# A change to a kernel

A Trainium2 kernel in raw Bass. Each change is traced through the code before it is run; then its result is given, and at the end why.

## The inputs

From the reference program:

~~~python
D_MODEL = 1024
BATCH = 1
SEQ = 512
DEPTH = 2
N_MIXERS = 4
EXPAND = 2
D_INNER = EXPAND * D_MODEL
EPS = 1e-6
SSD_HEAD_DIM = 64
SSD_HEADS = D_INNER // SSD_HEAD_DIM
SSD_GROUPS = 8
SSD_HPG = SSD_HEADS // SSD_GROUPS
SSD_STATE = 128
SSD_CONV = 5
SSD_CHUNK = 128
SSD_CONV_DIM = D_INNER + 2 * SSD_GROUPS * SSD_STATE
SSD_PROJ = D_INNER + SSD_CONV_DIM + 2 * SSD_HEADS
GLA_HEADS = 4
GLA_DK = D_MODEL // 2 // GLA_HEADS
GLA_DV = D_INNER // GLA_HEADS
GLA_RANK = 16
GLA_NORMALIZER = 16.0
GLA_CHUNK = 64
GLA_QK = GLA_HEADS * GLA_DK
GLA_PROJ = 2 * GLA_QK + 2 * D_INNER + 2 * GLA_RANK
HY_ORDER = 2
HY_SHORT = 3
HY_EMB = 33
HY_BANDS = (HY_EMB - 1) // 2
HY_FFN = 64
HY_INNER = 2
HY_FAST_PCT = 0.3
HY_SLOW_PCT = 1.5
HY_TARGET = 1e-2
HY_PROJ = (HY_ORDER + 2) * D_INNER
HY_FILT = 2 * HY_ORDER * D_INNER
ML_HEADS = 4
ML_DH = D_INNER // ML_HEADS
ML_DK = ML_DH // 2
ML_CONV = 5
ML_CHUNK = 64
ML_PROJ = 3 * D_INNER + 4 * ML_HEADS
DEPTH_2 = 1
CONV_CH = D_MODEL // 2
def setup_inputs(seed=0):
    out = dict(first_inputs(seed))
    for name, value in second_inputs(seed + 1).items():
        if name != "x":
            out[name + "_2"] = value
    return out
def setup_inputs(seed=0):
    import zlib
    import numpy as np
    out = dict(_drawn_inputs(seed))
    spreads = {}
    factors = {'ssd_d': 5.594,
     'ssd_gnorm': 3.005,
     'gla_norm': 3.199,
     'gla_b_gate': 8.0,
     'gla_onorm': 6.421,
     'norm_mix_g_2': 6.617,
     'conv_b_2': 4.364,
     'conv_ln_g_2': 7.59,
     'conv_ln_b_2': 8.0,
     'q_norm_g_2': 8.0,
     'kv_norm_g_2': 8.0,
     'norm_xattn_g_2': 8.0,
     'norm_mem_g_2': 8.0,
     'norm_mlp_g_2': 10.12,
     'final_norm_g_2': 7.969}
    for name, (base, spread) in spreads.items():
        noise = np.random.default_rng([zlib.crc32(name.encode()), seed]).standard_normal(out[name].shape)
        drawn = base * np.exp(spread * noise) if base else spread * noise
        out[name] = jnp.asarray(drawn.astype(out[name].dtype))
    for name, factor in factors.items():
        out[name] = (out[name] * factor).astype(out[name].dtype)
    return out
~~~

## The kernel

This version passes the check below. Parts that the changes do not touch are left out, as marked.

~~~python
from concourse import mybir
from contextlib import ExitStack
F32 = mybir.dt.float32
F32R = mybir.dt.float32r
I32 = mybir.dt.int32
ACT = mybir.ActivationFunctionType
ALU = mybir.AluOpType
AX = mybir.AxisListType
P = 128
T = 512
NT = T // P
D = 1024
# ... lines 13 to 16 left out
SG = 8
SH = 32
HPG = SH // SG
HD = 64
GW = SI // SG
GH = 4
# ... lines 23 to 25 left out
WS = 3
# ... lines 27 to 47 left out
def mm3(pe, out, lh, ll, rh, rl, first, last, skip=False):
# ... lines 49 to 51 left out
def spread(ap, n):
    return ap.rearrange("p (a o) -> p a o", o=1).broadcast_to([ap.shape[0], ap.shape[1], n])
# ... lines 54 to 67 left out
def w_view(c, n):
    kt, cols = c.units[n][:2]
    cut = [w[:, n % WS, 0:kt * cols].rearrange("p (k m) -> p k m", k=kt) for w in (c.w_hi, c.w_lo)]
    return cut[0], cut[1]
# ... lines 72 to 87 left out
def split_lo(c, dve, n):
# ... lines 89 to 93 left out
    dve.tensor_tensor(lo, raw_view(c, n), hi.bitcast(F32), ALU.subtract).then_inc(c.w_split, 1)
# ... lines 95 to 125 left out
def square_tile(c, act, m, final, gain=None):
# ... lines 127 to 131 left out
    if gain:
        act.activation(c.sq[:, n % 2, :], c.h[:, m, :], ACT.Square, scale=gain(m)).then_inc(c.square_ready, 1)
# ... lines 134 to 159 left out
def scale_tile(c, act, nx, m, final):
    act.wait_ge(*final)
    act.activation(c.uh[:, m, :], c.h[:, m, :], ACT.Copy, scale=nx.gain(m)).then_inc(c.v_rounded, 1)
def scale_rest(c, dve, nx, m):
    dve.wait_ge(c.v_rounded, nx.v + m + 1)
    dve.scalar_tensor_tensor(out=c.ul[:, m, :], in0=c.h[:, m, :], scalar=nx.gain(m),
                             in1=c.uh[:, m, :].bitcast(F32), op0=ALU.mult, op1=ALU.subtract).then_inc(c.v_rest, 1)
# ... lines 167 to 172 left out
def next_rough(c, act, nx):
# ... lines 174 to 176 left out
    act.activation(c.rstd, c.q[0][:, :], ACT.Ln, scale=1.0 / D, bias=c.eps[:, 0:1]).then_inc(c.rooted, 1)
    act.wait_ge(c.rooted, 2 * nx.ones + 1)
    act.activation(c.rstd, c.rstd, ACT.Exp, scale=-0.5).then_inc(c.rooted, 1)
# ... lines 180 to 187 left out
RING = 6
# ... lines 189 to 214 left out
def ssd_stage(nc, c, A, plan, gain):
# ... lines 216 to 222 left out
    with ExitStack() as ctx:
# ... lines 224 to 229 left out
        at_cols = sb("cum_at_cols", [P, NT, 64])
        cum_rows = nc.dram_tensor("ssd_cum_rows", (NT, SG, 2, HPG, P), F32, kind="Internal").ap()
# ... lines 232 to 234 left out
        s_v, s_a, s_t = sem("dt_dve"), sem("dt_act"), sem("dt_t")
        flat = lambda b: b[:, :, :].rearrange("p t h -> p (t h)")
        with ExitStack() as pre:
# ... lines 238 to 348 left out
            def _(act):
# ... lines 350 to 358 left out
                act.activation(rx[:, :], ssq[:, :], ACT.Ln, scale=1.0 / D, bias=c.eps[:, 0:1]).then_inc(s_rx, 1)
                act.wait_ge(s_rx, 1)
                act.activation(rx[:, :], rx[:, :], ACT.Exp, scale=-0.5).then_inc(s_rx, 1)
                act.wait_ge(s_fine, 4)
                for t in (3,):
                    act.activation(xn[:, t, :], xrow[:, t, :], ACT.Copy, scale=rx[:, t:t + 1]).then_inc(s_xn, 1)
                split_hi(c, act, first)
                act.wait_ge(s_par, 1)
                for k in range(KT):
                    act.wait_ge(s_ut, k + 1)
                    act.activation(c.uh[:, k, :], c.q[k % 4][:, :], ACT.Copy, scale=par[:, gn + k:gn + k + 1])\
# ... lines 370 to 374 left out
                act.activation(raw[:, :], bank(c, dt_tile)[0:64, :], ACT.Identity, bias=vec[:, 0:1])\
# ... lines 376 to 379 left out
                act.activation(e[:, :], e[:, :], ACT.Exp, scale=-1.0).then_inc(s_a, 1)
# ... lines 381 to 387 left out
            def _(dve):
# ... lines 389 to 396 left out
                for k in range(KT):
                    dve.wait_ge(s_uh, k + 1)
                    dve.scalar_tensor_tensor(out=c.ul[:, k, :], in0=c.q[k % 4][:, :],
                                             scalar=par[:, gn + k:gn + k + 1], in1=c.uh[:, k, :].bitcast(F32),
                                             op0=ALU.mult, op1=ALU.subtract).then_inc(s_ul, 1)
                split_lo(c, dve, first + 1)
                dve.wait_ge(s_a, 3)
                dve.tensor_scalar(s1[:, :], e[:, :], 2.0, None, ALU.add).then_inc(s_v, 1)
                dve.wait_ge(s_v, 1)
                dve.reciprocal(s1[:, :], s1[:, :]).then_inc(s_v, 1)
                dve.wait_ge(s_v, 2)
                dve.tensor_tensor(s1[:, :], s1[:, :], e[:, :], ALU.mult).then_inc(s_v, 1)
                dve.wait_ge(s_v, 3)
                dve.tensor_tensor(s2[:, :], s1[:, :], s1[:, :], ALU.mult).then_inc(s_v, 1)
                dve.wait_ge(s_v, 4)
                dve.tensor_scalar(ser[:, :], s2[:, :], 1.0 / 15, None, ALU.mult).then_inc(s_v, 1)
                for j, d in enumerate((13, 11, 9, 7, 5, 3)):
                    dve.wait_ge(s_v, 5 + j)
                    dve.scalar_tensor_tensor(out=ser[:, :], in0=ser[:, :], scalar=1.0 / d, in1=s2[:, :],
                                             op0=ALU.add, op1=ALU.mult).then_inc(s_v, 1)
                    if j == 2:
                        split_lo(c, dve, first + 2)
                dve.wait_ge(s_v, 11)
# ... lines 420 to 430 left out
                dve.tensor_tensor_scan(cum[0:32, :], go[0:32, :], la[0:32, :], 0.0, ALU.mult, ALU.add)\
                   .then_inc(s_v, 1)
                dve.tensor_tensor_scan(cum[32:64, ::-1], go[32:64, ::-1], la[32:64, ::-1], 0.0, ALU.mult,
                                       ALU.add).then_inc(s_v, 1)
# ... lines 435 to 449 left out
        mb = lambda n, s, d=F32: main.enter_context(nc.sbuf_tensor("ssd_" + n, s, d))
# ... lines 451 to 455 left out
        t1, t2 = work[:, 0, :], work[:, 1, :]
        xw = mb("xw", [P, 2, 3, GW])
        bt = mb("b_tok", [P, T])
        cbm = mb("cb", [P, 2, T])
        steps = mb("cum_steps", [P, RING, 2, HPG, P])
        mm = mb("m", [P, 2, HPG, P])
        st = mb("state", [P, 3, 2 * GW])
        ex = mb("exp_cum", [P, 4, T])
        y = mb("y", [P, 2, T])
        parts = mb("state_parts", [P, 2 * (T - P)])
        rstd = parts[:, 0:T]
        s_fin = sem("y_complete")
        s_cw = sem("cum_rows_written")
        s_bl = [sem(f"cum_steps_loaded{r}") for r in range(RING)]
        s_el = sem("exp_cum_loaded")
# ... lines 471 to 491 stand in the diff
            return (2 * g, 2 * g + 1, 2 * SG + g, 3 * SG + g)[j]
        def tap(k, ct):
            col = at["ssd_conv_w"] + k * 32 + ct
            return par[:, col:col + 1]
        def conv_out(g, j):
            return xt[:, g % 2, j, :] if j < 2 else bct[:, 0, :] if j == 2 else cmat(g)
        def cmat(g):
            return bct[:, 1 + g % 2, :]
        def head(cols, d, t, g):
            return cols[:, t, 32 * d + HPG * g:32 * d + HPG * (g + 1)]
        def unit_in(i, k):
            return plan.get((i, k))
        def before(i, k):
            return (i, k - 1) if k else (i - 1, NU - 1)
        def tile_of(i, k):
# ... lines 507 to 509 left out
        def _(sp):
            def load_steps(j):
                t, g = j % NT, j // NT
                if j >= RING:
                    sp.wait_ge(s_m, 3 * (j - RING + 1))
                rows = cum_rows[t, g, :, :, :].rearrange("d h l -> (d h l)")
                sp.dma_start(steps[:, j % RING, :, :, :].rearrange("p d h l -> p (d h l)"),
                             rows.rearrange("(o m) -> o m", o=1).broadcast_to([P, 2 * HPG * P]))\
                  .then_inc(s_bl[j % RING], 16)
# ... lines 519 to 528 left out
            for j in range(RING, NT * SG):
                i, k = (j - RING) // NT + 1, (j - RING) % NT + 3
# ... lines 531 to 533 left out
            for n in range(first, end + 3):
                if n == first + 5:
                    sp.wait_ge(s_v, 13)
# ... lines 537 to 543 left out
                if first + 5 <= n < first + 5 + RING:
# ... lines 545 to 548 left out
                for j in after.get(n, ()):
                    if j > 0:
                        load_steps(j)
                    else:
                        load_exponents(-j)
            c.load_gate_weights(sp)
            load_unit(c, sp, end + 3)
        @part.gpsimd
        def _(pool):
            pool.wait_ge(s_go, 3)
            pool.wait_ge(s_ut, KT)
            def complete(g, p):
                base = 6 * g + 3 * p
                for d, a in ((0, slice(P, T)), (1, slice(0, T - P))):
                    pool.wait_ge(s_asm, base + 2 + d)
                    if d:
                        pool.wait_ge(s_fin, base + 1)
                    pool.tensor_tensor(y[:, p, a], y[:, p, a], parts[:, d * (T - P):(d + 1) * (T - P)],
                                       ALU.add).then_inc(s_fin, 1)
# ... lines 568 to 577 stand in the diff
                    pool.tensor_tensor(flat_steps[0], flat_steps[0], flat_steps[1], ALU.add).then_inc(s_join, 1)
                if g not in G:
                    continue
                if k == 7:
                    complete(g, 0)
                if 2 <= k <= 5:
                    t = k - 2
                    pool.wait_ge(s_cbm, 2 * g + 2)
                    if g or t:
                        pool.wait_ge(s_m, 3 * (4 * g + t) - 1)
# ... lines 588 to 593 stand in the diff
        def _(pe):
            def y_intra(g, t):
                pe.wait_ge(s_m, 3 * (4 * g + t + 1))
                if t == 0:
                    pe.wait_ge(s_xp, 3 * g + 3)
                    pe.wait_ge(s_xw, 4 * g + 4)
                for p in range(2):
                    for h in range(2):
                        a = slice(HD * h, HD * (h + 1))
                        last = pe.matmul(q[p][a, t * P:(t + 1) * P], xp[:, t, p, a], mm[:, t % 2, 2 * p + h, :],
                                         start=True, stop=True, skip_group_check=True)
                last.then_inc(s_y, 1)
            def contributions(g, j):
                if j == 0:
                    pe.wait_ge(s_xw, 4 * g + 4)
                    pe.wait_ge(s_xp, 3 * g + 3)
                if j == 1:
                    pe.wait_ge(s_cbm, 2 * g + 2)
# ... lines 612 to 614 left out
                for d, t in ((0, j), (1, NT - 1 - j)):
                    b = slice(t * P, (t + 1) * P)
                    jj = j if d == 0 else 2 - j
                    last = pe.matmul(dst[:, d * GW:(d + 1) * GW], bt[:, b], xw[:, d, jj, :], start=True, stop=True)
# ... lines 619 to 633 left out
            for i, k in slots:
# ... lines 635 to 642 left out
                if (i, k) == (0, 4):
                    pe.wait_ge(s_v, 13)
# ... lines 645 to 650 left out
                if (i, k) == (0, 5):
                    pe.wait_ge(s_v, 15)
                    pe.matmul(q[0][:, 0:NT * 64], c.ones[:, :], flat(lac), start=True, stop=True).then_inc(s_t, 1)
                if k == 1 and f in G:
# ... lines 655 to 658 left out
                if g not in G:
                    continue
                if k == 0:
                    pe.wait_ge(s_silu, g + 1)
                    if g == 0:
                        pe.wait_ge(s_v, 17)
# ... lines 665 to 675 left out
                    last.then_inc(s_tx, 1)
# ... lines 677 to 679 left out
                    last.then_inc(s_cb, 1)
# ... lines 681 to 692 left out
        def _(act):
            act.wait_ge(s_par, 2)
            for i, k in slots:
                g, f = i - 1, i - 2
                pi, pk = before(i, k)
                if (pi, pk) in plan and pk in CONV:
# ... lines 699 to 701 left out
                    if cj == 2 and pi:
                        act.wait_ge(s_cb, pi)
# ... lines 704 to 707 left out
                    act.activation(conv_out(pi, cj), bank(c, t)[:, :], ACT.Identity, scale=tap(2, ct),
                                   bias=par[:, at["ssd_conv_b"] + ct:at["ssd_conv_b"] + ct + 1])\
                       .then_inc(s_center, 1)
                if (i, k) == (0, 7):
                    act.wait_ge(s_v, 17)
                    act.activation(cumc[:, :, :], cumc[:, :, :], ACT.Exp).then_inc(s_a, 1)
                    act.activation(flat(et), q[0][:, 0:NT * 64], ACT.Exp).then_inc(s_a, 1)
                if pk in (0, 1) and pi - 1 in G:
# ... lines 716 to 728 left out
                if k in (2, 5) and g in G:
# ... lines 730 to 732 left out
                if k == 1 and g in G:
                    act.wait_ge(s_tx, g + 1)
                    if g:
                        act.wait_ge(s_y, 4 * g)
                    for b in range(2):
                        src = q[b][:, :].rearrange("p (t j m) -> p t j m", t=2, j=2)
                        act.activation(xp[:, 2 * b:2 * b + 2, :, :], src, ACT.Copy).then_inc(s_xp, 1)
                    if g:
                        act.wait_ge(s_con, 3 * g)
                    act.activation(bt[:, :], q[2][:, :], ACT.Copy).then_inc(s_xp, 1)
                if k == 1 and f in G:
                    act.wait_ge(s_fin, 6 * f + 6)
                    act.wait_ge(s_y, 4 * f + 4)
                    for p in range(2):
                        act.activation(squares[:, p, :], y[:, p, :], ACT.Square).then_inc(s_sq, 1)
                if k == 2 and f in G:
                    act.wait_ge(s_nrm, f + 1)
                    act.activation(rstd, q[4][:, :], ACT.Ln, scale=1.0 / GW, bias=c.eps[:, 0:1])\
                       .then_inc(s_rs, 1)
                    act.wait_ge(s_rs, 2 * f + 1)
                    act.activation(rstd, rstd, ACT.Exp, scale=-0.5).then_inc(s_rs, 1)
                if k == 3 and f in G:
                    act.wait_ge(s_yn, 2 * f + 2)
                    if f:
                        act.wait_ge(c.tile_done, c.tiles_before[plan[SSD_AT[f - 1, 1]] + 1])
# ... lines 758 to 771 stand in the diff
                    act.activation(steps[:, r, 0, :, :], steps[:, r, 0, :, :], ACT.Exp, scale=-1.0).then_inc(s_decay, 1)
                if k == 7:
                    if i in G:
                        for j in CONV:
                            act.wait_ge(*free_value(c, tile_of(i, j)))
                        act.activation(xt[:, i % 2, :, :], xt[:, i % 2, :, :], ACT.Silu)
                        both = bct[:, 0:2 + i % 2:1 + i % 2, :]
                        act.activation(both, both, ACT.Silu).then_inc(s_silu, 1)
                    if g in G:
                        act.wait_ge(*free_value(c, tile_of(i, 1)))
                        act.activation(zs[:, g % 2, :, :], zs[:, g % 2, :, :], ACT.Silu).then_inc(s_zsilu, 1)
                    if i < NI - 1:
                        act.preload_act_table_set(LN_EXP)
            next_rough(c, act, nx)
        @part.vector
        def _(dve):
# ... lines 788 to 798 left out
            def assemble(g, p):
# ... lines 800 to 807 left out
                col = at["ssd_d"] + 2 * g + p
                dve.scalar_tensor_tensor(out=y[:, p, :], in0=xt[:, g % 2, p, :], scalar=par[:, col:col + 1],
# ... lines 810 to 814 left out
            for i, k in slots:
                g, f = i - 1, i - 2
                pi, pk = before(i, k)
                if (pi, pk) in plan and pk in CONV:
                    cj = CONV[pk]
                    t, ct = tile_of(pi, pk), conv_tile(pi, cj)
                    dve.wait_ge(s_center, 4 * pi + cj + 1)
                    dst, src = conv_out(pi, cj), bank(c, t)
                    for tp, last in ((0, 0), (1, 0), (3, 0), (4, 1)):
# ... lines 824 to 830 left out
                        else:
                            ins.then_inc(s_tap, 1)
                            taps[0] += 1
                            dve.wait_ge(s_tap, taps[0])
                if (i, k) == (0, 5):
                    dve.wait_ge(s_t, 1)
                    dve.tensor_copy(flat(dtc), q[1][:, 0:NT * 64]).then_inc(s_v, 1)
                    dve.tensor_copy(flat(lac), q[2][:, 0:NT * 64]).then_inc(s_v, 1)
                    dve.tensor_copy(flat(at_cols), q[3][:, 0:NT * 64]).then_inc(s_v, 1)
                if (i, k) == (0, 6):
                    dve.wait_ge(s_t, 2)
                    dve.wait_ge(s_v, 16)
                    dve.tensor_tensor(flat(cumc), q[0][:, 0:NT * 64], flat(at_cols), ALU.subtract).then_inc(s_v, 1)
                if (i, k) == (0, 7):
                    dve.wait_ge(s_a, 5)
                    dve.tensor_tensor(flat(wc), flat(dtc), flat(cumc), ALU.mult).then_inc(s_v, 1)
# ... lines 847 to 860 left out
                if k == 3 and f in G:
                    dve.wait_ge(s_yh, f + 1)
                    dve.tensor_tensor(yl[:, :, :], y[:, :, :], yh[:, :, :].bitcast(F32), ALU.subtract)\
                       .then_inc(s_yl, 1)
                if k == 0 and f in G and i < NI - 1:
                    assemble(f, 1)
                if k == 1 and g in G:
                    if g:
                        dve.wait_ge(s_t2, 4 * g)
                    else:
                        dve.wait_ge(s_v, 18)
                    dve.wait_ge(s_cb, g + 1)
                    for d, mask in ((0, c.ge), (1, c.le)):
                        dve.tensor_tensor(cbm[:, d, :].rearrange("p (t l) -> p t l", t=NT),
                                          q[3][:, :].rearrange("p (t l) -> p t l", t=NT),
                                          again(mask[:, :], NT), ALU.mult).then_inc(s_cbm, 1)
                    dve.wait_ge(s_xp, 3 * g + 2)
                    if g:
                        dve.wait_ge(s_con, 3 * g)
                    for d, t0, nt in ((0, 0, 2), (0, 2, 1), (1, 1, 1), (1, 2, 2)):
                        src = q[t0 // 2][:, (t0 % 2) * GW:(t0 % 2 + nt) * GW]
                        w = wc[:, t0:t0 + nt, 32 * d + HPG * g:32 * d + HPG * (g + 1)]
                        for u in range(nt):
                            ins = dve.tensor_tensor(
                                xw[:, d, t0 - d + u, :].rearrange("p (h m) -> p h m", h=HPG),
                                src[:, u * GW:(u + 1) * GW].rearrange("p (h m) -> p h m", h=HPG),
                                spread(w[:, u, :], HD), ALU.mult)
                        ins.then_inc(s_xw, 1)
                if k == 2 and f in G:
                    dve.wait_ge(s_rs, 2 * f + 2)
                    for p in range(2):
                        col = at["ssd_gnorm"] + 2 * f + p
                        dve.scalar_tensor_tensor(out=y[:, p, :], in0=y[:, p, :], scalar=par[:, col:col + 1],
                                                 in1=rstd, op0=ALU.mult, op1=ALU.mult).then_inc(s_yn, 1)
                if 2 <= k <= 5 and g in G:
                    t = k - 2
                    m = 3 * (4 * g + t)
                    v = t1.rearrange("p (h l) -> p h l", h=HPG)
                    if t == 0:
                        dve.wait_ge(s_cbm, 2 * g + 2)
                    if 4 * g + t:
                        dve.wait_ge(s_m, m)
                    dve.tensor_tensor(v, again(cbm[:, 0, t * P:(t + 1) * P], HPG),
                                      spread(head(dtc, 0, t, g), P), ALU.mult).then_inc(s_m, 1)
# ... lines 905 to 913 left out
                    dve.tensor_tensor(mm[:, t % 2, :, :].rearrange("p h l -> p (h l)"), t1,
                                      steps[:, (4 * g + t) % RING, 0, :, :].rearrange("p h l -> p (h l)"), ALU.mult)\
                       .then_inc(s_m, 1)
                if 3 <= k <= 5 and g in G:
# ... lines 918 to 923 left out
                    else:
                        dve.wait_ge(s_st, 7 * g + 3 * j - 2)
                        for d, t in ((0, j), (1, NT - 1 - j)):
                            s4 = lambda e: st[:, e, d * GW:(d + 1) * GW].rearrange("p (h m) -> p h m", h=HPG)
                            dve.tensor_tensor(s4(j), s4(j - 1), spread(head(et, d, t, g), HD), ALU.mult)\
# ... lines 929 to 932 left out
                if k == 7 and g in G:
# ... lines 934 to 941 left out
def gla_units(c, A):
    w_in, w_out = A["gla_w_in"][0], A["gla_w_out"][0]
    QK = GH * P
# ... lines 945 to 947 left out
    for i in range(GH + 1):
        for k in range(NU):
# ... lines 950 to 953 left out
            elif i < GH and (k < 6 or (i, k) in GLA_Z):
                col = (i * P if k == 0 else QK + i * P if k == 1 else
                       2 * QK + i * GV + (k - 2) * P if k < 6 else 2 * QK + SI + i * GV + GLA_Z[i, k] * P)
                add_units(c, [w_in[:, col:col + P].rearrange("(k p) m -> p k m", p=P)], 1)
# ... lines 958 to 962 left out
def gla_stage(nc, c, A, plan, gain, gains):
    par, at = c.par, c.at
    w_in = A["gla_w_in"][0]
    QK = GH * P
# ... lines 967 to 972 left out
    with ExitStack() as ctx:
# ... lines 974 to 1007 left out
        G = range(GH)
        def unit_in(i, k):
            return plan.get((i, k))
# ... lines 1011 to 1022 left out
        def z_slot(i, j):
            return next(k for k in range(NU) if GLA_Z.get((i, k)) == j)
# ... lines 1025 to 1047 left out
        def _(pe):
# ... lines 1049 to 1067 left out
            for i, k in slots:
# ... lines 1069 to 1078 left out
                if k < 2 and f in G:
# ... lines 1080 to 1087 left out
                if g not in G:
# ... lines 1089 to 1144 left out
        def _(act):
# ... lines 1146 to 1158 left out
            for i, k in slots:
# ... lines 1160 to 1163 left out
                if GLA_OUT.get((pi, pk), (0,))[0] == GH - 1:
# ... lines 1165 to 1170 left out
                if k == 0 and f in G:
# ... lines 1172 to 1178 left out
                    act.activation(rstd[:, :], ssq[:, :], ACT.Ln, scale=1.0 / GV, bias=c.eps[:, 0:1])\
                       .then_inc(s_rs, 1)
                    act.wait_ge(s_rs, 2 * f + 1)
                    act.activation(rstd[:, :], rstd[:, :], ACT.Exp, scale=-0.5).then_inc(s_rs, 1)
                    if f == 0:
                        silu(f)
                if k == 1 and g in G:
# ... lines 1186 to 1188 left out
                    for d in range(2):
                        b = par[:, at["gla_b_gate"] + 4 * d + g:at["gla_b_gate"] + 4 * d + g + 1]
                        act.activation(em[:, d, :], q[d][:, :], ACT.Abs, bias=b).then_inc(s_act, 1)
                        act.wait_ge(s_act, 6 * g + 3 * d + 1)
                        act.activation(em[:, d, :], em[:, d, :], ACT.Exp, scale=-1.0).then_inc(s_act, 1)
                        act.wait_ge(s_act, 6 * g + 3 * d + 2)
                        act.activation(em[:, d, :], em[:, d, :], ACT.Ln, bias=1.0).then_inc(s_act, 1)
                if k == 2 and g in G:
                    act.wait_ge(s_cen, 5 * g + 5)
                    act.activation(ep[:, :, :], lg[:, :, :], ACT.Exp, scale=1.0 / 16).then_inc(s_e, 1)
                    act.activation(em[:, :, :], lg[:, :, :], ACT.Exp, scale=-1.0 / 16).then_inc(s_e, 1)
                    for b in (mid, tot, dif):
                        act.activation(b[:, :, :], b[:, :, :], ACT.Exp, scale=1.0 / 16).then_inc(s_e, 1)
# ... lines 1202 to 1208 left out
                if 4 <= k <= 7 and g in G:
# ... lines 1210 to 1215 left out
                if k == 5 and g in G:
# ... lines 1217 to 1221 left out
                if k in (5, 6) and f in G and i < GH:
                    round_y(f, k - 5)
                if 8 <= k <= 13 and g in G:
# ... lines 1225 to 1230 left out
                    act.activation(con[:, :], q[4][:, :], ACT.Copy, scale=dif[:, d, t:t + 1]).then_inc(s_cs, 1)
# ... lines 1232 to 1235 left out
                    act.activation(sth[:, d, :], st[:, d, :], ACT.Copy, scale=mid[:, d, nt:nt + 1])\
# ... lines 1237 to 1242 left out
            act.activation(c.rstd, q[1][:, :], ACT.Ln, scale=1.0 / D, bias=c.eps[:, 1:2]).then_inc(c.rooted, 1)
            act.activation(c.sumsq[:, :], q[0][:, :], ACT.Ln, scale=1.0 / D, bias=c.eps[:, 0:1])\
               .then_inc(s_first, 1)
            act.wait_ge(c.rooted, 2 * nx.ones + 1)
            act.activation(c.rstd, c.rstd, ACT.Exp, scale=-0.5).then_inc(c.rooted, 1)
            act.wait_ge(s_first, 1)
            act.activation(c.sumsq[:, :], c.sumsq[:, :], ACT.Exp, scale=-0.5).then_inc(s_first, 1)
            split_hi(c, act, nx.n + 3)
        @part.vector
        def _(dve):
            def rest_y(f, half):
# ... lines 1254 to 1256 left out
                dve.tensor_tensor(lo[:, :, :], zs[:, a, :], hi[:, :, :].bitcast(F32), ALU.subtract)\
# ... lines 1258 to 1264 left out
            for i, k in slots:
# ... lines 1266 to 1305 left out
                if k == 0 and f in G:
# ... lines 1307 to 1312 left out
                if k in (1, 2) and f in G:
                    dve.wait_ge(s_ot, 2 * f + k)
                    dve.wait_ge(s_z, f + 1)
                    for j in (2 * k - 2, 2 * k - 1):
                        col = at["gla_onorm"] + j
                        dve.scalar_tensor_tensor(out=zs[:, j, :], in0=q[2 + j % 2][:, :],
                                                 scalar=par[:, col:col + 1], in1=zs[:, j, :], op0=ALU.mult,
                                                 op1=ALU.mult).then_inc(s_y, 1)
                if k == 1 and g in G:
# ... lines 1322 to 1325 left out
                    for d in range(2):
# ... lines 1327 to 1330 left out
                        dve.tensor_tensor(lg[:, d, :], lg[:, d, :], em[:, d, :], ALU.subtract).then_inc(s_lg, 1)
# ... lines 1332 to 1344 left out
                    dve.tensor_tensor(dif[:, :, :], tot[:, :, :], mid[:, :, :], ALU.subtract).then_inc(s_cen, 1)
                    for d in range(2):
                        for u in range(2):
                            a = slice(u * T // 2, (u + 1) * T // 2)
                            dve.tensor_tensor(
                                lg[:, d, a].rearrange("p (t l) -> p t l", t=2),
                                lg[:, d, a].rearrange("p (t l) -> p t l", t=2),
                                spread(mid[:, d, 2 * u:2 * u + 2], P), ALU.subtract).then_inc(s_cen, 1)
                if k == 2 and g in G:
# ... lines 1354 to 1359 left out
                if k == 3 and g in G:
                    dve.wait_ge(s_hi, 2 * g + 2)
                    for d in range(2):
                        dve.tensor_tensor(ql[:, d, :], ep[:, d, :], qh[:, d, :].bitcast(F32), ALU.subtract)\
                           .then_inc(s_lo, 1)
                        dve.tensor_tensor(kl[:, d, :], em[:, d, :], kh[:, d, :].bitcast(F32), ALU.subtract)\
# ... lines 1366 to 1368 left out
                if 4 <= k <= 7 and g in G:
# ... lines 1370 to 1372 left out
                    dve.tensor_tensor(vl[:, :, a], q[4][:, :].rearrange("p (t v) -> p t v", t=NT),
                                      vh[:, :, a].bitcast(F32), ALU.subtract).then_inc(s_vtl, 1)
                if k == 5 and g in G:
                    dve.wait_ge(s_kth, 2 * g + 2)
                    for d in range(2):
                        dve.tensor_tensor(kl[:, d, :], q[2 + d][:, :], kh[:, d, :].bitcast(F32), ALU.subtract)\
# ... lines 1379 to 1387 left out
                    if f in G:
# ... lines 1389 to 1391 left out
                    dve.tensor_tensor(atl[:, :], con[:, :], ath[:, :].bitcast(F32), ALU.subtract)\
                       .then_inc(s_atl, 1)
                if k in (5, 6) and f in G and i < GH:
                    rest_y(f, k - 5)
                if 8 <= k <= 13 and g in G:
# ... lines 1397 to 1408 left out
                    dve.scalar_tensor_tensor(out=stl[:, d, :], in0=st[:, d, :], scalar=mid[:, d, nt:nt + 1],
                                             in1=sth[:, d, :].bitcast(F32), op0=ALU.mult, op1=ALU.subtract)\
# ... lines 1411 to 1473 left out
def mix_project_stage(nc, c, A, cqh, cql, ckh, ckl, tbl, ks, z):
    par, at, q = c.par, c.at, c.q
    fine = c.refinements
    with ExitStack() as pre:
# ... lines 1478 to 1493 left out
        s_fine, s_first, s_sig, s_z, s_tap = (sem(n) for n in ("refined", "first_normed", "sigmoids", "gated", "taps"))
        c.conv_gated, c.conv_first_taps = s_z, s_tap
# ... lines 1496 to 1541 left out
        def _(act):
            for n in range(n0, n0 + 2):
                split_hi(c, act, n)
            for k in range(N + 1):
# ... lines 1546 to 1551 left out
                if k in (5, 7):
                    e = (k - 5) // 2
                    act.wait_ge(s_sum, e + 1)
                    act.activation(rs[:, e, :], q[e][:, :], ACT.Ln, scale=1.0 / (QL, KL)[e],
                                   bias=c.eps[:, 0:1]).then_inc(s_rs, 1)
                    act.wait_ge(s_rs, 2 * e + 1)
                    act.activation(rs[:, e, :], rs[:, e, :], ACT.Exp, scale=-0.5).then_inc(s_rs, 1)
# ... lines 1559 to 1576 left out
        def _(dve):
# ... lines 1578 to 1580 left out
            for k in range(N + 1):
# ... lines 1582 to 1614 left out
                if k in (5, 7):
# ... lines 1616 to 1625 left out
                    dve.tensor_tensor(lo[:, :, :], src, hi[:, :, :].bitcast(F32), ALU.subtract)\
# ... lines 1627 to 1649 left out
                if 9 <= k:
                    for n in (2 * k - 18, 2 * k - 17):
                        w, b = at["conv_w_2"] + CT * n, at["conv_b_2"]
                        if n == 0:
                            dve.wait_ge(s_jn, 1)
                            dve.wait_ge(s_z, 1)
                            dve.tensor_scalar(q[4][:, :], z[:, 0, 0:T], par[:, w:w + 1], par[:, b:b + 1],
                                              ALU.mult, ALU.add).then_inc(s_tap, 1)
                        else:
                            dve.wait_ge(s_tap, n)
                            dve.scalar_tensor_tensor(out=q[4][:, :], in0=z[:, 0, n:n + T],
                                                     scalar=par[:, w:w + 1], in1=q[4][:, :], op0=ALU.mult,
                                                     op1=ALU.add).then_inc(s_tap, 1)
    return part
def mix_attention_stage(nc, c, A, cqh, cql, ckh, ckl, tbl, ks, z, gates, acc):
# ... lines 1665 to 1667 left out
    with ExitStack() as ctx:
# ... lines 1669 to 1681 left out
        (s_tap, s_prod, s_add, s_neg, s_sc, s_mx, s_ex, s_rc, s_t, s_pt, s_pv, s_on, s_ot, s_oh, s_ol) = (
# ... lines 1683 to 1685 left out
        c.gates_ready, c.conv_taps, c.conv_last_added, c.o_rest = sem("gates"), s_tap, s_add, s_ol
# ... lines 1687 to 1786 left out
        def _(act):
# ... lines 1788 to 1801 left out
            def products(i):
                for e in range(2 * i, min(2 * i + 2, CW)):
                    w = par[:, at["conv_w_2"] + CT * e + LAST:at["conv_w_2"] + CT * e + LAST + 1]
                    src = z[:, LAST, e:e + T]
                    if e == 0:
                        act.wait_ge(c.conv_gated, CT)
                        b = par[:, at["conv_b_2"] + LAST:at["conv_b_2"] + LAST + 1]
                        act.activation(acc[:, LAST, :], src, ACT.Identity, scale=w, bias=b).then_inc(s_prod, 1)
                    else:
                        if e > 2:
                            act.wait_ge(s_add, e - 2)
                        act.activation(prod[:, e % 2, :], src, ACT.Copy, scale=w).then_inc(s_prod, 1)
# ... lines 1814 to 1828 left out
            for h in range(MH):
                split_hi(c, act, gate(2 * h) + 2)
                for r, (i, b, a) in enumerate(ROWS):
# ... lines 1832 to 1835 left out
                    act.activation(pr[:, P_ROW[i]:P_ROW[i] + P * (i + 1)], q[b][:, a:a + P * (i + 1)],
                                   ACT.Exp, bias=mx[:, i:i + 1], accum_out=sm[:, i:i + 1]).then_inc(s_ex, 1)
# ... lines 1838 to 1860 left out
        def _(dve):
            done = [0]
            def conv(n):
                for m, k in taps[done[0]:done[0] + n]:
# ... lines 1865 to 1868 left out
                    if done[0]:
                        dve.wait_ge(s_tap, done[0])
                    else:
                        dve.wait_ge(c.conv_first_taps, 12)
                    if k == 0:
                        dve.wait_ge(c.conv_gated, m + 1)
                        dve.tensor_scalar(dst, src, par[:, w:w + 1], par[:, b:b + 1], ALU.mult, ALU.add)\
                           .then_inc(s_tap, 1)
                    else:
                        dve.scalar_tensor_tensor(out=dst, in0=src, scalar=par[:, w:w + 1], in1=q[4][:, :],
                                                 op0=ALU.mult, op1=ALU.add).then_inc(s_tap, 1)
# ... lines 1880 to 1892 left out
            def normalise(h):
# ... lines 1894 to 1897 left out
                dve.tensor_tensor(rows[:, :, h * QN:(h + 1) * QN],
                                  q[3][:, 0:NT * QN].rearrange("p (t m) -> p t m", t=NT),
                                  spread(rc[:, h % 2, :], QN), ALU.mult).then_inc(s_on, 1)
# ... lines 1901 to 1937 left out
            for m in range(CT):
                dve.wait_ge(s_oh, m + 1)
                dve.tensor_tensor(c.ul[:, m, :], q[m][:, :], c.uh[:, m, :].bitcast(F32), ALU.subtract)\
                   .then_inc(s_ol, 1)
    return part
def merge_stage(nc, c, A, gates, acc, memh, meml, first_gain, gain):
    par, at, q = c.par, c.at, c.q
    with ExitStack() as ctx:
# ... lines 1946 to 2008 left out
        def _(act):
# ... lines 2010 to 2012 left out
            for k in range(N + 1):
# ... lines 2014 to 2019 left out
                if k == 1:
                    act.wait_ge(s_var, 1)
                    act.activation(rstd[:, :], q[1][:, :], ACT.Ln, scale=1.0 / CC, bias=c.eps[:, 0:1])\
                       .then_inc(s_rs, 1)
                    act.wait_ge(s_rs, 1)
                    act.activation(rstd[:, :], rstd[:, :], ACT.Exp, scale=-0.5).then_inc(s_rs, 1)
                if k == 2:
                    for m in range(CT):
                        act.wait_ge(s_n, m + 1)
                        b = at["conv_ln_b_2"] + m
                        act.activation(acc[:, m, :], acc[:, m, :], ACT.Silu, bias=par[:, b:b + 1])\
# ... lines 2031 to 2042 left out
                if k == 10:
                    act.wait_ge(s_msq, MT)
                    act.activation(mem_rstd[:, :], ms[:, :], ACT.Ln, scale=1.0 / D, bias=c.eps[:, 0:1])\
                       .then_inc(s_mrs, 1)
                    act.wait_ge(s_mrs, 1)
                    act.activation(mem_rstd[:, :], mem_rstd[:, :], ACT.Exp, scale=-0.5).then_inc(s_mrs, 1)
                if k in (13, 14):
                    for m in range(4 * (k - 13), 4 * (k - 13) + 4):
                        act.wait_ge(s_mt, m + 1)
                        g = at["norm_mem_g_2"] + m
                        act.activation(memh[:, m, :], q[m % 4][:, 0:MEM], ACT.Copy, scale=par[:, g:g + 1])\
# ... lines 2054 to 2071 left out
        def _(dve):
            for n in range(n0, n0 + 2):
                split_lo(c, dve, n)
            for k in range(N + 1):
# ... lines 2076 to 2101 left out
                if k == 2:
                    for m in range(CT):
                        dve.wait_ge(s_chi, m + 1)
                        dve.tensor_tensor(c.ul[:, CT + m, :], acc[:, m, :], c.uh[:, CT + m, :].bitcast(F32),
                                          ALU.subtract).then_inc(s_clo, 1)
                if 5 <= k <= 8:
                    for m in (2 * (k - 5), 2 * (k - 5) + 1):
                        dve.wait_ge(s_hi, m + 1)
                        dve.tensor_tensor(ml[:, m, :], gates[:, m, :], mh[:, m, :].bitcast(F32),
                                          ALU.subtract).then_inc(s_lo, 1)
# ... lines 2112 to 2117 left out
                if k in (13, 14):
                    for m in range(4 * (k - 13), 4 * (k - 13) + 4):
                        g = at["norm_mem_g_2"] + m
                        dve.wait_ge(s_mhi, m + 1)
                        dve.scalar_tensor_tensor(out=meml[:, m, :], in0=q[m % 4][:, 0:MEM],
                                                 scalar=par[:, g:g + 1], in1=memh[:, m, :].bitcast(F32),
                                                 op0=ALU.mult, op1=ALU.subtract).then_inc(s_mlo, 1)
# ... lines 2125 to 2133 left out
def mix_and_cross_stages(nc, c, A, first_gain, cross_gain, mlp_gain):
    with ExitStack() as outer:
        ob = lambda n, s, d=F32: outer.enter_context(nc.sbuf_tensor("mix_" + n, s, d))
        gates = ob("gates", [P, 16, T])
        with ExitStack() as mid:
            mb = lambda n, s, d=F32: mid.enter_context(nc.sbuf_tensor("mix_" + n, s, d))
# ... lines 2140 to 2154 left out
def cross_stage(nc, c, A, memh, meml, gain):
    q = c.q
    MT = MEM // P
    scale = float(P) ** -0.5
    with ExitStack() as ctx:
# ... lines 2160 to 2166 left out
        (s_sc, s_mx, s_ex, s_rc, s_pn, s_t, s_pth, s_ptl, s_vt, s_v, s_pv, s_oh, s_ol) = (sem(n) for n in (
# ... lines 2168 to 2185 left out
        def _(pe):
# ... lines 2187 to 2216 left out
            def outputs(h):
                pe.wait_ge(s_pth, h + 1)
                pe.wait_ge(s_ptl, h + 1)
                pe.wait_ge(s_v, h + 1)
# ... lines 2221 to 2277 left out
        def _(act):
# ... lines 2279 to 2288 left out
            def exps(h):
# ... lines 2290 to 2294 left out
                for i in range(NT):
                    act.activation(pr[:, h % 2, i, :], q[i // 2][:, i % 2 * MEM:(i % 2 + 1) * MEM], ACT.Exp,
                                   bias=mx[:, i:i + 1], accum_out=sm[:, i:i + 1]).then_inc(s_ex, 1)
# ... lines 2298 to 2344 left out
        def _(dve):
            def query_scaled(h):
                t = tile(query[h])
                dve.wait_ge(c.tile_done, t + 1)
                dve.scalar_tensor_tensor(out=qf[:, h, :], in0=bank(c, t)[:, :], scalar=scale, in1=c.rstd,
# ... lines 2350 to 2359 left out
            def normalise(h):
# ... lines 2361 to 2363 left out
                dve.tensor_tensor(pr[:, h % 2, :, :], pr[:, h % 2, :, :], spread(sm[:, :], MEM), ALU.mult)\
# ... lines 2365 to 2370 left out
            def value_rows(h):
                dve.wait_ge(s_vt, h + 1)
                dve.tensor_copy(v[:, :, h * P:(h + 1) * P], q[4][:, 0:MEM].rearrange("p (b v) -> p b v", b=MT))\
                   .then_inc(s_v, 1)
            def rest(h):
                dve.wait_ge(s_oh, h + 1)
                dve.tensor_tensor(ol[:, h, :], q[4][:, :], oh[:, h, :].bitcast(F32), ALU.subtract)\
# ... lines 2378 to 2427 left out
def mlp_stage(nc, c, A, out, gain):
# ... lines 2429 to 2432 left out
    with ExitStack() as ctx:
# ... lines 2434 to 2491 left out
        def _(act):
# ... lines 2493 to 2516 left out
            act.activation(rt[:, :], c.q[4][:, 0:NT], ACT.Ln, scale=1.0 / D, bias=c.eps[:, 0:1])\
               .then_inc(s_root, 1)
            act.wait_ge(s_root, 1)
            act.activation(rt[:, :], rt[:, :], ACT.Exp, scale=-0.5).then_inc(s_root, 1)
            act.wait_ge(s_fine, 4)
            act.wait_ge(s_tp, KT)
            for t in range(NT):
                act.activation(rows[:, t, T:D], c.q[t][:, :], ACT.Copy, scale=rt[:, t:t + 1]).then_inc(s_right, 1)
# ... lines 2525 to 2528 left out
        def _(dve):
            for n in range(n0, n0 + 2):
                split_lo(c, dve, n)
            for k in range(N + 1):
                if k and (k - 1) // KT % 2 == 0:
# ... lines 2534 to 2544 left out
                    dve.tensor_tensor(al[:, m, :], sq[:, m % 2, :], ah[:, m, :].bitcast(F32), ALU.subtract)\
# ... lines 2546 to 2567 left out
def build(nc, A, out):
# ... lines 2569 to 2571 left out
    with ExitStack() as ctx:
        sb = lambda n, s, d=F32: ctx.enter_context(nc.sbuf_tensor(n, s, d))
        sem = lambda n: ctx.enter_context(nc.semaphore(n))
# ... lines 2575 to 2635 left out
        col = lambda name: (lambda k: par[:, at[name] + k:at[name] + k + 1])
# ... lines 2637 to 2741 left out
~~~

## The check

Each version is built for the chip and then run in the instruction-level simulator with its race detector on. The run must end, and the outputs must be finite and agree with the reference within bounds. A version can fail by a data race, a semaphore race, a deadlock, NaN or inf, wrong values, a read of memory that it has not written, or a refusal by the build. The simulator fills memory that was never written with NaN and refuses most reads of bytes that still belong to an earlier tile.

## Change 1, to the kernel above

~~~diff
--- before.py
+++ after.py
@@ -471,21 +471,23 @@
         yh, yl = mb("y_hi", [P, 2, T], F32R), mb("y_lo", [P, 2, T], F32R)
         squares = mm[:, :, :, :].rearrange("p t h l -> p t (h l)")
         q = c.q
-        (s_center, s_tap, s_silu, s_zsilu, s_tx, s_cb, s_xp, s_xw, s_cbm, s_cut,
+        (s_center, s_tap, s_silu, s_zsilu, s_tx, s_cb, s_xp, s_xw, s_cbm, s_less, s_cut,
          s_join, s_decay, s_t2, s_m, s_y, s_con, s_st, s_int, s_ee, s_asm, s_sq, s_nrm,
          s_rs, s_yn, s_yh, s_yl) = (sem(n) for n in (
              "centre_tap", "taps", "conv_done", "gate_done", "transposed", "cb_products",
-             "token_copies", "xw", "cb_masked", "steps_cut",
+             "token_copies", "xw", "cb_masked", "steps_less", "steps_cut",
              "steps_joined", "decays", "backward_part", "m_parts", "y_intra", "contributions",
              "states", "y_inter", "exp_cum_ready", "assembled",
              "squared", "square_sums", "rstd_ready", "normed", "y_rounded", "y_rest"))
         G = range(SG)
         CONV = {2: 0, 3: 1, 5: 2, 6: 3}
+        LESS = {(0, 7): ((0, 0), (0, 1), (0, 2), (0, 3))}
         CUT = {(0, 7): ((0, 0), (0, 1)), (1, 0): ((0, 2), (0, 3))}
         DECAY = {(1, 0): ((0, 0), (0, 1)), (1, 1): ((0, 2), (0, 3))}
         for g in range(1, SG):
-            for t, cut, decay in ((0, (g, 3), (g, 4)), (1, (g, 4), (g, 5)), (2, (g, 5), (g, 6)),
-                                   (3, (g, 6), (g + 1, 0))):
+            for t, less, cut, decay in ((0, (g, 2), (g, 3), (g, 4)), (1, (g, 3), (g, 4), (g, 5)),
+                                        (2, (g, 4), (g, 5), (g, 6)), (3, (g, 5), (g, 6), (g + 1, 0))):
+                LESS[less] = LESS.get(less, ()) + ((g, t),)
                 CUT[cut] = CUT.get(cut, ()) + ((g, t),)
                 DECAY[decay] = DECAY.get(decay, ()) + ((g, t),)
         def conv_tile(g, j):
@@ -568,10 +570,21 @@
                 pool.wait_ge(s_fin, base + 2)
                 pool.wait_ge(s_zsilu, g + 1)
                 pool.tensor_tensor(y[:, p, :], y[:, p, :], zs[:, g % 2, p, :], ALU.mult).then_inc(s_fin, 1)
+            def less_steps(i, k):
+                for pg, t in LESS.get((i, k), ()):
+                    j = 4 * pg + t
+                    pool.wait_ge(s_bl[j % RING], 16 * (j // RING + 1))
+                    if not j:
+                        pool.wait_ge(s_v, 16)
+                    for d in range(2):
+                        pool.tensor_tensor(steps[:, j % RING, d, :, :], steps[:, j % RING, d, :, :],
+                                           spread(head(at_cols, d, t, pg), P), ALU.subtract).then_inc(s_less, 1)
             for i, k in slots:
                 g = i - 1
                 if k == 0 and i - 2 in G:
                     complete(i - 2, 1)
+                if g not in G:
+                    less_steps(i, k)
                 for pg, t in CUT.get((i, k), ()):
                     pool.wait_ge(s_cut, 4 * pg + t + 1)
                     flat_steps = [steps[:, (4 * pg + t) % RING, d, :, :].rearrange("p h l -> p (h l)") for d in range(2)]
@@ -588,6 +601,7 @@
                     pool.tensor_tensor(t2.rearrange("p (h l) -> p h l", h=HPG),
                                        again(cbm[:, 1, t * P:(t + 1) * P], HPG),
                                        spread(head(dtc, 1, t, g), P), ALU.mult).then_inc(s_t2, 1)
+                less_steps(i, k)
             c.second_mixer_set_up(pool, [(s_nrm, SG), (s_y, 4 * SG), (s_st, 7 * SG), (s_m, 12 * SG)])
             add_squares(c, pool)
         @part.tensor
@@ -758,14 +772,9 @@
                     act.activation(yh[:, :, :], y[:, :, :], ACT.Copy).then_inc(s_yh, 1)
                 for pg, t in CUT.get((i, k), ()):
                     r = (4 * pg + t) % RING
-                    act.wait_ge(s_bl[r], 16 * ((4 * pg + t) // RING + 1))
-                    act.wait_ge(s_v, 16)
-                    for d in range(2):
-                        for h in range(HPG):
-                            col = 32 * d + HPG * pg + h
-                            last = act.activation(steps[:, r, d, h, :], steps[:, r, d, h, :], ACT.Relu,
-                                                  scale=-1.0, bias=at_cols[:, t, col:col + 1])
-                    last.then_inc(s_cut, 1)
+                    act.wait_ge(s_less, 2 * (4 * pg + t + 1))
+                    act.activation(steps[:, r, :, :, :], steps[:, r, :, :, :], ACT.Relu, scale=-1.0)\
+                       .then_inc(s_cut, 1)
                 for pg, t in DECAY.get((i, k), ()):
                     act.wait_ge(s_join, 4 * pg + t + 1)
                     r = (4 * pg + t) % RING
~~~

### Trace

1. Hunks in order.
 - Names: semaphore `s_less` ("steps_less") is added.
 - Tables: a table `LESS` of slots is added, one slot ahead of `CUT` for g >= 1 and all four tiles at (0, 7) for g = 0.
 - Pool: `less_steps` subtracts `at_cols` from `steps` in place for d = 0, 1. It is called before the `CUT` loop if g is not in G, otherwise at the end of the slot.
 - Activation: the 8 small Relu instructions with a bias column, and the waits on `s_bl` and `s_v` 16, become one Relu over `steps[:, r, :, :, :]` with `scale=-1.0`, behind `s_less`.
 - No buffer, bank or shape is new.

2. Unpacking. The targets up to `s_less, s_cut` number 11: center, tap, silu, zsilu, tx, cb, xp, xw, cbm, less, cut. The strings up to "steps_cut" also number 11, with "steps_less" in tenth place. The rest is unchanged, so every name keeps its string.

3. Arithmetic. Before: Relu(-step + at). Now Pool forms step - at, and Relu(-1 * (step - at)) is Relu(at - step), the same number apart from the sign of a zero. The old column was `32 * d + HPG * pg + h` at `at_cols[:, t, ...]`. `head(at_cols, d, t, pg)` takes `cols[:, t, 32d + 4pg : 32d + 4pg + 4]`, the same four columns, and `spread(..., P)` makes [128, 4, 128], matching `steps[:, r, d, :, :]`. For (pg, t, d) = (3, 2, 1) both give columns 44 to 47 of tile 2.

4. Legality. All operands of the subtract are fp32 in SBUF, so the rule that Pool cannot access PSUM is not touched. Pool already takes a spread second input, in the `t2` product with `head(dtc, 1, t, g)`. The output equals in0 with the same pattern, so each element is read before it is replaced. The Relu covers [128, 2, 4, 128], 1024 contiguous elements of one ring slot. Scale without a bias already occurs in `act.activation(e[:, :], e[:, :], ACT.Exp, scale=-1.0)`.

5. Which slots does Pool serve, and is any `LESS` key skipped or run twice? At i = 0, g = -1 is outside G: slot (0, 7) runs j = 0, 1, 2, 3, then the joins for (0, 0) and (0, 1), then `continue`, so the tail call is not reached. Keys (g, 2) to (g, 5) for g = 1..7 fall at i = 1..7, where Pool's own g is 0..6, in G: only the tail call runs. The order is j = 0..3, 4 at (1, 2), 5 at (1, 3), 6 at (1, 4), 7 at (1, 5), 8 at (2, 2), up to 31 at (7, 5). Each j runs once, in ascending order.

6. Counts. Each j adds 2 to `s_less`, so after j it holds 2(j + 1), exactly the Activation wait: 2 for j = 0, 30 for j = 14, 64 for j = 31. Only Pool increments it, in queue order, and nothing in this stage clears it, so a value has one meaning. The wait covers both d halves before the single Relu.

7. The Activation queue lost `s_bl` and `s_v` 16. Is its read still ordered after the DMA and the column write? Pool waits `s_bl[j % RING]` at 16 * (j // RING + 1): 16 for j = 0, 48 for j = 14, 96 for j = 31, the removed values. Every increment of 16 is a full completion, and a slot's next load stands behind `s_m`, so partial counts of two loads cannot mix. The chain is DMA, Pool, Activation. `at_cols` is Vector's third copy in (0, 5): `s_v` goes 13 to 14, 15, 16, and Pool waits 16 at j = 0, ahead of all later Pool reads. The printed code after that only reads `at_cols`, and it lives in the outer `ctx`, so no later tile of this stage takes it over.

8. In the ring, who could still touch slot r when Pool writes it? `load_steps(j)` for j >= 6 waits `s_m` >= 3(j - 5), the third part of tile j - 6, whose instruction is Vector's read of `steps[..., 0]`. That read follows the decay, which follows the join, which follows the Relu. Pool's subtract comes after the new load. Next, Pool's join waits `s_cut` >= j + 1, incremented by the whole-slot Relu, so it cannot meet half of it. Tile 7 uses slot 1; tile 1 left it before load 7. Consecutive Pool instructions are no barrier between Q7 cores, but each subtract and join uses the same partitions on every operand, so no core reads another's output.

9. Can slot (0, 7) lock? Pool now waits for loads 2 and 3 there, ahead of joins (0, 0) and (0, 1). Activation in (0, 7) needs only `s_less` 4, that is loads 0 and 1, as its old `s_bl` waits did. It then reaches (1, 0), where `CUT` (0, 2), (0, 3) used to wait for loads 2 and 3 itself, before `DECAY` asks for the joins. Between those points the printed Activation lines wait on nothing of Pool's. The late joins thus need only what Activation already needed there. Loads 2 and 3 are below RING and wait for no `s_m`. SP's `s_v` 13 precedes all of this.

10. Middle slots, g = 3. Pool's tail at (3, 4) subtracts j = 14, whose load is placed by `(j - RING) // NT + 1, (j - RING) % NT + 3` = (3, 3) and waits `s_m` >= 27, the last part of tile 8. Tile 8 is Vector's slot (3, 2). Pool has issued `t2` for tiles 8, 9, 10 before that tail, so Vector is not held by it. For j = 15: tail at (3, 5), load placed at (3, 4), `s_m` 30, tile 9 at (3, 3). For j = 12: load placed at (2, 5). For j = 13: at (2, 6). Each load is placed at least one slot before its tail. The exact unit is set in left-out lines 531 to 533, which are not guessed at.

11. Cross-engine cycle in (3, 3) to (3, 6)? Activation's `CUT` at (3, 4) for j = 13 waits for Pool's tail of (3, 3). That tail follows `s_m` >= 3 * 9 - 1 = 26, the second part of tile 8 on Vector in (3, 2). Vector's third part there needs a decay of tile 8, made at (2, 4), long past. At the end, j = 31 is subtracted at (7, 5), cut at (7, 6), decayed at (8, 0). Every edge points to an earlier slot. Pool's `s_cut` wait at the start of a slot faces an Activation instruction whose `s_less` came from the previous slot's tail. No cycle forms. Activation's wait `s_fin` >= 6f + 6 at k = 1 rests on `complete(i - 2, 1)`, at the head of Pool's k = 0, before any tail.

12. Weighing. Arithmetic, columns, counts and ring reuse match. The riskiest new access is Pool's in-place subtract on a freshly loaded ring slot. It is closed by `pool.wait_ge(s_bl[j % RING], 16 * (j // RING + 1))` and, downstream, by `act.wait_ge(s_less, 2 * (4 * pg + t + 1))`. What remains is the left-out placement of SP's loads against Pool's one-slot-earlier wait, where the printed formula leaves a slot of slack. The forecast is a pass.

Verdict before the run: it passes the check (chance of passing: 88 in 100).

### Result

The version passed the check. It also gave the right result on a Trainium2 chip.

## Why change 1 passed

A near version deadlocked:

~~~text
DeadlockException: Deadlock detected!
simulate(): machine quiescent with 21 timeline(s) still parked — deadlock:
  core 0 I-10230: parked on SemWait { wait: SyncWait { sync_type: semaphore, id: 163, ant_name: Some("ssd_steps_less"), wait_mode: sem_ge_imm, wait_value: Some(6), wait_reg: None }, receive_overhead_ns: 8 }
  core 0 I-125: parked on SemWait { wait: SyncWait { sync_type: semaphore, id: 103, ant_name: Some("weights_split"), wait_mode: sem_ge_imm, wait_value: Some(9), wait_reg: None }, receive_overhead_ns: 0 }
[cut]
~~~

From that version to this one:

~~~diff
--- before.py
+++ after.py
@@ -482,5 +482,5 @@
         G = range(SG)
         CONV = {2: 0, 3: 1, 5: 2, 6: 3}
-        LESS = {(0, 7): ((0, 0), (0, 1)), (1, 0): ((0, 2), (0, 3))}
+        LESS = {(0, 7): ((0, 0), (0, 1), (0, 2), (0, 3))}
         CUT = {(0, 7): ((0, 0), (0, 1)), (1, 0): ((0, 2), (0, 3))}
         DECAY = {(1, 0): ((0, 0), (0, 1)), (1, 1): ((0, 2), (0, 3))}
~~~

The weak place is the order of Pool's own queue. A slot with `g` in `G` runs the `CUT` loop first, with `pool.wait_ge(s_cut, 4 * pg + t + 1)`, and `less_steps` only at its end. A tile listed in `LESS` and `CUT` for the same such slot makes Pool wait for Activation's Relu, while the Relu waits for a subtract queued behind Pool's wait.

The near version did this at (1, 0) with tiles (0, 2) and (0, 3). Pool would wait `s_cut` >= 3. Activation, for tile 2, waits `act.wait_ge(s_less, 2 * (4 * pg + t + 1))`, that is 6. The message shows a wait parked on `ssd_steps_less` for 6. Pool's own parked line is not in the shown text, so its part is read from the code. The parked `weights_split` wait for 9 is likely a consequence.

Here `LESS = {(0, 7): ((0, 0), (0, 1), (0, 2), (0, 3))}` puts all four subtracts in a slot where `g` is -1. There `if g not in G:` calls `less_steps` ahead of the joins, so `s_less` can reach 8 before Pool reaches (1, 0). For `g` >= 1 each subtract lies one slot before its cut. The deciding rule, that a wait blocks what follows it on its queue, is seen in the code order and the message.

The trace in hindsight. The forecast was right. Steps 1 and 5 decided it: step 5 puts j = 0 to 3 before the joins of (0, 7), and step 1 puts each later subtract a slot before its cut. Step 9 adds that loads 2 and 3 need no `s_m`, but neither step says that the same pair listed at (1, 0) would lock.

Step 11 is false in "Every edge points to an earlier slot": Activation's cuts of tiles 0 and 1 in (0, 7) need subtracts of that same slot, and in every `CUT` slot Pool's `s_cut` wait needs the Relu of that same slot. It is also false in "whose `s_less` came from the previous slot's tail": for tiles 0 to 3 it came from the early call in (0, 7), where the tail is not reached.

Steps 9 and 10 lean on the placement of SP's loads in left-out lines. The result settles that doubt for the simulator run and the chip run.

To carry over. When a stage is moved to an engine that also waits for a later stage of the same item, check slot by slot, the first ones included, that its queue issues the new work before that wait; a table entry one slot later can close a cycle.
